# A change to a kernel

A Trainium2 kernel in raw Bass. Each change is traced through the code before it is run; then its result is given, and at the end why.

## The inputs

From the reference program:

~~~python
D_MODEL = 1024
BATCH = 1
SEQ = 512
DEPTH = 2
N_MIXERS = 4
HEAD_DIM = 64
ROPE_THETA = 10000.0
NORM_EPS = 1e-6
PLE_DIM = 256
Q_BLOCK = 128
NEG_INF = -1e30
DIFF_HEADS = D_MODEL // (2 * HEAD_DIM)
DIFF_VDIM = 2 * HEAD_DIM
DIFF_IN = 4 * DIFF_HEADS * HEAD_DIM + DIFF_HEADS * DIFF_VDIM
DIFF_OUT = DIFF_HEADS * DIFF_VDIM
DIFF_LAMBDA_STD = 0.1
NSA_HEADS = D_MODEL // HEAD_DIM
NSA_GROUPS = 4
NSA_CMP_LEN = 32
NSA_CMP_STRIDE = 16
NSA_CMP_HIDDEN = 128
NSA_SLC_BLOCK = 64
NSA_TOPN = 16
NSA_N_LOCAL = 2
NSA_WINDOW = 512
NSA_Q_CHUNK = 16
NSA_FORCE_BONUS = 1e4
NSA_IN = NSA_HEADS * HEAD_DIM + 6 * NSA_GROUPS * HEAD_DIM + 3 * NSA_HEADS
NSA_OUT = NSA_HEADS * HEAD_DIM
MOBA_HEADS = D_MODEL // HEAD_DIM
MOBA_BLOCK = 256
MOBA_TOPK = 3
MOBA_Q_CHUNK = 8
MOBA_IN = 3 * MOBA_HEADS * HEAD_DIM
MOBA_OUT = MOBA_HEADS * HEAD_DIM
DIL_PATTERNS = ((128, 1), (512, 4), (2048, 16))
DIL_HEADS = 8
DIL_Q_BLOCK = 64
DIL_IN = len(DIL_PATTERNS) * 3 * DIL_HEADS * HEAD_DIM
~~~

The reference program's inputs, by name, type and shape:

~~~text
x: float32 [1, 512, 1024]
p: float32 [2, 1, 512, 256]
positions: int32 [1, 512]
norm_gains: float32 [2, 4, 1024]
ple_norm_g: float32 [2, 1024]
ple_gate_w: float32 [2, 1024, 1024]
ple_proj_w: float32 [2, 256, 1024]
ffn_w_up: float32 [2, 1024, 5632]
ffn_conv_w: float32 [2, 3, 5632]
ffn_conv_b: float32 [2, 5632]
ffn_w_down: float32 [2, 2816, 1024]
diff_w_in: float32 [1, 1024, 3072]
diff_w_out: float32 [1, 1024, 1024]
diff_lam_q1: float32 [1, 64]
diff_lam_k1: float32 [1, 64]
diff_lam_q2: float32 [1, 64]
diff_lam_k2: float32 [1, 64]
diff_subln_g: float32 [1, 128]
nsa_w_in: float32 [1, 1024, 2608]
nsa_w_out: float32 [1, 1024, 1024]
nsa_ck_pos: float32 [1, 32, 64]
nsa_ck_w1: float32 [1, 32, 64, 128]
nsa_ck_w2: float32 [1, 128, 64]
nsa_cv_pos: float32 [1, 32, 64]
nsa_cv_w1: float32 [1, 32, 64, 128]
nsa_cv_w2: float32 [1, 128, 64]
moba_w_in: float32 [0, 1024, 3072]
moba_w_out: float32 [0, 1024, 1024]
dil_w_in: float32 [0, 1024, 4608]
dil_w_out: float32 [0, 512, 1024]
~~~

## The kernel

This version passes the check below. Parts that the changes do not touch are left out, as marked.

~~~python
from contextlib import ExitStack, contextmanager
import math
import numpy as np
import concourse.bass as bass
import concourse.mybir as mybir
F32 = mybir.dt.float32
F32R = mybir.dt.float32r
BF16 = mybir.dt.bfloat16
I32 = mybir.dt.int32
ALU = mybir.AluOpType
ACT = mybir.ActivationFunctionType
AX = mybir.AxisListType
P = 128
SEQ = 512
D = 1024
TT = SEQ // P
KT = D // P
HEAD = 64
HALF = D // 2
# ... lines 20 to 25 left out
DIFF_HEADS = D // (2 * HEAD)
LAMBDA_INIT = 0.8 - 0.6 * math.exp(-0.3 * 0)
GROUPS = 4
GHEADS = D // HEAD // GROUPS
CMP_LEN = 32
CMP_STRIDE = 16
N_CMP = (SEQ - CMP_LEN) // CMP_STRIDE + 1
N_PAD = 32
CMP_HIDDEN = 128
FF = 2816
FT = FF // P
PLE = 256
RING = 4
RAW = 2
PLAN, _at = {}, 0
# ... lines 41 to 44 left out
    PLAN[_name] = _at
# ... lines 46 to 56 left out
class Chain:
    def __init__(self, engine, sem):
        self.engine, self.sem, self.base, self.n = engine, sem, 0, 0
    def step(self, ins):
        ins.then_inc(self.sem, 1)
        self.n += 1
# ... lines 63 to 68 stand in the diff
        with self.engine.Fori(start, end) as i:
            self.base, self.n = before + per * (i - start), 0
            yield i
            assert self.n == per, (self.n, per)
        self.base, self.n = before + per * (end - start), 0
def trunk(nc, x_in, w_in, const_in, gain_in, conv_in, subln_in, lam_in, pos_in, pT_in, w1_in,
          cpos_in, w2_in, out):
    ctx = ExitStack()
    with ctx:
        def sb(name, shape, dt=F32, on=ctx):
            return on.enter_context(nc.sbuf_tensor(name, shape, dt))
        x = sb("x", [P, TT, D])
        nT_hi = sb("nT_hi", [P, KT, SEQ], F32R)
        nT_lo = sb("nT_lo", [P, KT, SEQ], F32R)
        w_raw = [sb(f"w_raw{i}", [P, D]) for i in range(RAW)]
        w_hi = [sb(f"w_hi{i}", [P, D], F32R) for i in range(RING)]
# ... lines 85 to 88 left out
        g_post = sb("g_post", [P, D])
        xn = sb("xn", [P, D])
# ... lines 91 to 99 left out
        yst = sb("yst", [P, 3, TT])
# ... lines 101 to 104 left out
        y0 = sb("y0", [P, TT, HALF])
# ... lines 106 to 119 left out
        (V, oT0_hi, oT0_lo, qT0, qT1, kT0, kT1, sh, t1, t2, pr, amix, pT, o_raw, o_nrm, o_sq) = overlay(
            ("V", [P, TT, D], F32), ("oT0_hi", [P, KT, SEQ], F32R), ("oT0_lo", [P, KT, SEQ], F32R),
            ("qT0", [P, SEQ], F32), ("qT1", [P, SEQ], F32), ("kT0", [P, SEQ], F32), ("kT1", [P, SEQ], F32),
            ("sh", [P, SEQ], F32), ("t1", [P, SEQ], F32), ("t2", [P, SEQ], F32),
            ("pr", [P, 2, 2, SEQ], F32), ("amix", [P, 2, SEQ], F32), ("pT", [P, 2, SEQ], F32),
            ("o_raw", [P, TT, P], F32), ("o_nrm", [P, TT, P], F32), ("o_sq", [P, TT, P], F32))
# ... lines 126 to 133 left out
        (oT1_hi, oT1_lo, kcmp, Vblk, gates, w1, zb, hid_k, hid_v, cpos, w2, ksh, kt1, kt2, kr) = overlay(
            *keep1, ("w1", [P, CMP_LEN, CMP_HIDDEN], F32), ("zb", [P, GROUPS, N_CMP, CMP_LEN], F32),
            ("hid_k", [P, GROUPS, N_PAD], F32), ("hid_v", [P, GROUPS, N_PAD], F32),
            ("cpos", [P, CMP_LEN], F32), ("w2", [P, 2, HEAD], F32),
            ("ksh", [HEAD, SEQ], F32), ("kt1", [HEAD, SEQ], F32), ("kt2", [HEAD, SEQ], F32),
            ("kr", [HEAD, SEQ], F32))
# ... lines 140 to 151 left out
        banks_a = ctx.enter_context(nc.psum_tensor("banks_a", [P, 4, 512], F32))
        banks_b = ctx.enter_context(nc.psum_tensor("banks_b", [P, 4, 512], F32))
        A, B = [banks_a[:, n, :] for n in range(4)], [banks_b[:, n, :] for n in range(4)]
# ... lines 155 to 171 left out
        S = {n: ctx.enter_context(nc.semaphore(n)) for n in names}
# ... lines 173 to 176 left out
        def _(sp):
            def load(u, slot, turn_):
                sp.dma_start(w_raw[slot][:, :], w_in[u]).then_inc(S[f"w_in{slot}"], 16)
# ... lines 180 to 191 left out
            for t in range(TT):
                sp.wait_ge(S["x_updated"], 4 * (3 * LAYERS - 1) + t + 1)
# ... lines 194 to 196 left out
        def _(pool):
            chain = Chain(pool, S["chain_pool"])
# ... lines 199 to 212 left out
            def o_rinv(h):
# ... lines 214 to 216 left out
                for n in range(NEWTON):
# ... lines 218 to 220 left out
                    last = pool.tensor_tensor(y, y, e, ALU.mult)
                    if n < NEWTON - 1:
                        link(last)
                last.then_inc(S["orinv_done"], 1)
# ... lines 225 to 236 left out
        def _(act):
            chain = Chain(act, S["chain_act"])
            link = chain.link
            def signal(ins, name, value):
                ins.then_inc(S[name], 1)
                act.wait_ge(S[name], value)
            def w_high(u, i=0, per=0):
                if u >= UNITS:
                    return
                if u >= RING:
                    act.wait_ge(S["units_done"], u + 1 - RING + per * i)
                act.wait_ge(S[f"w_in{u % RAW}"], 16 * (u // RAW + 1) + 16 * (per // RAW) * i)
                act.activation(w_hi[u % RING][:, :], w_raw[u % RAW][:, :], ACT.Copy).then_inc(S["w_hi_done"], 1)
            def stats(q, t):
                if q == 0:
                    act.wait_ge(S["x_in"], 16 * TT)
                else:
                    act.wait_ge(S["x_updated"], 4 * (q - 1) + t + 1)
                link(act.activation(junk[:, :], x[:, t, :], ACT.Square, accum_out=ss[:, t:t + 1]))
                signal(act.activation(std[:, t:t + 1], ss[:, t:t + 1], ACT.Sqrt, bias=eps[:, :], scale=1.0 / D),
                       "std_done", 4 * q + t + 1)
            def nT_high(q, t):
                for b in range(2):
                    act.wait_ge(S["xT_done"], 8 * q + 2 * t + b + 1)
                    signal(act.activation(nT_hi[:, 4 * b:4 * b + 4, tok(t)],
                                          B[b][:, :].rearrange("p (k n) -> p k n", k=4), ACT.Copy),
                           "nhi_done", 8 * q + 2 * t + b + 1)
            def gains(q, r):
                if q:
                    act.wait_ge(S["nlo_done"], 8 * q)
                act.dma_start(g_pre[:, :], gain_in[GAINS * (q // 3) + 2 * (q % 3), :, :]).then_inc(S["gain_in"], 16)
# ... lines 268 to 276 stand in the diff
                    link(act.activation(junk[:, 0:HALF], y0[:, t, :], ACT.Square, accum_out=yss[:, 0, t:t + 1]))
                    link(act.activation(yst[:, 0, t:t + 1], yss[:, 0, t:t + 1], ACT.Identity, bias=eps[:, :],
                                        scale=1.0 / D))
                for k in range(n // 2, n - 4):
                    w_high(U + k + RING)
                def y_std(t):
                    if t < TT - 1:
                        act.wait_ge(S["tile_done"], 3 * phase + t + 1)
                    else:
                        act.wait_ge(S["units_done"], U + n)
                    link(act.activation(junk[:, 0:HALF], A[t][:, :], ACT.Square, accum_out=yss[:, 1, t:t + 1]))
                    signal(act.activation(yst[:, 1, t:t + 1], yss[:, 1, t:t + 1], ACT.Sqrt,
                                          bias=yst[:, 0, t:t + 1], scale=1.0 / D), "ystd_done", 4 * r + t + 1)
                y_std(0)
# ... lines 291 to 302 stand in the diff
                def pair(i, p, peeled):
                    j = 2 * i + p
                    slot = (U + 2 * p) % RING
                    del slot
                    if not peeled:
                        act.wait_ge(S["hlo_done"], FT * layer + j - 1)
                    def affine(v, dst, bank):
                        act.wait_ge(S["units_done"], U + 2 * j + v + 1)
                        f = j + v * FT
                        signal(act.activation(dst, bank[:, :], ACT.Identity, bias=conv[:, bass.ds(4 * f + 3, 1)],
                                              scale=conv[:, bass.ds(4 * f + 2, 1)]),
                               "aff_done", 2 * FT * layer + 2 * j + v + 1)
                    affine(0, y0[:, p, :], A[2 * p])
                    w_high(U + RING + 2 * p, i, RING)
                    affine(1, y0[:, 2 + p, :], A[2 * p + 1])
                    act.wait_ge(S["gateconv_done"], FT * layer + j + 1)
                    signal(act.activation(y0[:, p, :], y0[:, p, :], ACT.Gelu_apprx_tanh), "gelu_done",
                           FT * layer + j + 1)
                    w_high(U + RING + 2 * p + 1, i, RING)
                    act.wait_ge(S["h_done"], FT * layer + j + 1)
                    signal(act.activation(hT_hi[:, bass.ds(j, 1), :].rearrange("p a n -> p (a n)"),
                                          y0[:, 2 + p, :], ACT.Copy), "hhi_done", FT * layer + j + 1)
# ... lines 325 to 331 left out
            def embed(layer, q, phase):
                Ua, Up, Ub = (PLAN[f"gate{layer}a"], PLAN[f"ple{layer}"], PLAN[f"gate{layer}b"])
                act.wait_ge(S["units_done"], Ua)
# ... lines 335 to 339 left out
                def sigmoid(half, t, bank):
                    signal(act.activation(sg[:, t, :], bank[t][:, :], ACT.Sigmoid), "sig_done",
# ... lines 342 to 344 left out
                for k in range(2):
                    w_high(Up + k + RING)
                def second(t):
                    if t < TT - 1:
                        act.wait_ge(S["tile_done"], 3 * phase + t + 1)
                    else:
                        act.wait_ge(S["units_done"], Ub + 4)
                    act.wait_ge(S["xhalf_done"], 4 * layer + t + 1)
                    sigmoid(1, t, B)
                if layer == LAYERS - 1:
                    for t in range(TT):
                        second(t)
# ... lines 357 to 375 stand in the diff
            act.dma_start(pos_i[:, :], pos_in).then_inc(S["pos_in"], 16)
            act.dma_start(lam_v[:, :, :], lam_in).then_inc(S["lamv_in"], 16)
            act.dma_start(subg[:, :], subln_in).then_inc(S["sub_in"], 16)
            act.dma_start(conv[:, :], conv_in[0, :, :]).then_inc(S["conv_in"], 16)
            act.wait_ge(S["consts_ready"], 4)
            stats(0, 0)
            w_high(0)
            stats(0, 1)
            w_high(1)
            nT_high(0, 0)
            stats(0, 2)
            w_high(2)
            nT_high(0, 1)
            stats(0, 3)
            w_high(3)
# ... lines 391 to 430 left out
            def head(h, p, first=False, last=False, i=0, per=0, u=0):
# ... lines 432 to 440 left out
                if not last:
                    w_high(u, i, per)
# ... lines 443 to 445 left out
                if not last:
                    w_high(u + 1, i, per)
                p_turned(h, 3)
            UH = PLAN["qk"] + RING
            w_high(UH)
            w_high(UH + 1)
            act.wait_ge(S["lam_ready"], 1)
            head(0, 0, first=True, u=UH + 2)
            with chain.loop(0, (DIFF_HEADS - 2) // 2, 2) as i:
                for p in range(2):
# ... lines 456 to 464 stand in the diff
            gains(3, 2)
            act.dma_start(conv[:, :], conv_in[1, :, :]).then_inc(S["conv_in"], 16)
            embed(0, 3, 2)
            act.dma_start(w1[:, :, :], w1_in).then_inc(S["cmpw_in"], 16)
# ... lines 469 to 471 left out
            for k in range(GROUPS + 1):
                w_high(PLAN["cmp"] + RING + k)
            act.wait_ge(S["units_done"], PLAN["branch"] + 1)
            signal(act.activation(gates[:, :, :], B[2][:, 0:TT * 48].rearrange("p (t n) -> p t n", t=TT), ACT.Sigmoid),
# ... lines 476 to 488 left out
            def goT_high(pair):
                act.wait_ge(S["goT_done"], pair + 1)
                signal(act.activation(oT1_hi[:, bass.ds(pair, 1), :].rearrange("p a n -> p (a n)"),
                                      A[2][:, :], ACT.Copy), "goThi_done", pair + 1)
            def group(g, first, i=0, u=0, per=0):
                def step(h, qt):
                    return 16 * g + 4 * h + qt
                def gexps(h, qt):
                    n = (qt + 1) * P
                    for c in range(2):
                        act.wait_ge(S["gnegmax_done"], step(h, qt) + 1)
                        if not (first and h == 0 and qt < 2):
                            act.wait_ge(S["gT_done"], 2 * step(h, qt) - 2)
# ... lines 502 to 505 left out
                def gp_turned(h, qt):
                    n = (qt + 1) * P
                    act.wait_ge(S["gT_done"], 2 * step(h, qt) + 1)
                    if not (first and h == 0 and qt < 2):
                        act.wait_ge(S["gpv_done"], step(h, qt) - 1)
# ... lines 511 to 552 left out
        def _(dve):
            chain = Chain(dve, S["chain_dve"])
            link = chain.link
            def signal(ins, name, value):
                ins.then_inc(S[name], 1)
                dve.wait_ge(S[name], value)
            def prepare(q, t):
                if t:
                    dve.wait_ge(S["xT_done"], 8 * q + 2 * t)
                else:
                    dve.wait_ge(S["gain_in"], 16 * (q + 1))
                dve.wait_ge(S["std_done"], 4 * q + t + 1)
                link(dve.reciprocal(rinv[:, t:t + 1], std[:, t:t + 1]))
                signal(dve.scalar_tensor_tensor(xn[:, :], x[:, t, :], rinv[:, t:t + 1], g_pre[:, :], ALU.mult,
                                                ALU.mult), "xn_done", 4 * q + t + 1)
            def nT_low(q, t):
                for b in range(2):
                    dve.wait_ge(S["nhi_done"], 8 * q + 2 * t + b + 1)
                    signal(dve.tensor_tensor(nT_lo[:, 4 * b:4 * b + 4, tok(t)],
                                             B[b][:, :].rearrange("p (k n) -> p k n", k=4),
                                             nT_hi[:, 4 * b:4 * b + 4, tok(t)].bitcast(F32), ALU.subtract),
                           "nlo_done", 8 * q + 2 * t + b + 1)
            def output_norm(r, phase, name, n, q):
                U = PLAN[name]
                dve.wait_ge(S["units_done"], U + n // 2)
                for t in range(TT):
# ... lines 579 to 594 stand in the diff
                    update(t)
                    nT_low(q, t - 1)
                    prepare(q, t)
                nT_low(q, TT - 1)
            def rope(bank, dst, name, value, rows=slice(0, P), tmp=None):
                s_, a_, b_ = tmp
                chain.step(dve.tensor_tensor(a_, bank[rows, :], cosT[rows, :], ALU.mult))
                link(dve.stream_shuffle(s_, bank[rows, :], [(n + 16) % 32 for n in range(32)]))
                link(dve.tensor_tensor(b_, s_, sinT[rows, :], ALU.mult))
                signal(dve.tensor_tensor(dst, a_, b_, ALU.add), name, value)
            def mlp(layer, name):
                U = PLAN[name]
                del U
                def pair(i, p):
                    j = 2 * i + p
                    def taps(v, dst, bank):
                        f = j + v * FT
                        dve.wait_ge(S["aff_done"], 2 * FT * layer + 2 * j + v + 1)
                        link(dve.scalar_tensor_tensor(dst[:, 1:SEQ], bank[:, 0:SEQ - 1], conv[:, bass.ds(4 * f + 1, 1)],
                                                      dst[:, 1:SEQ], ALU.mult, ALU.add))
                        last = dve.scalar_tensor_tensor(dst[:, 2:SEQ], bank[:, 0:SEQ - 2], conv[:, bass.ds(4 * f, 1)],
                                                        dst[:, 2:SEQ], ALU.mult, ALU.add)
                        signal(last, ("gateconv_done", "conv_done")[v], FT * layer + j + 1)
                    taps(0, y0[:, p, :], A[2 * p])
                    taps(1, y0[:, 2 + p, :], A[2 * p + 1])
                    dve.wait_ge(S["gelu_done"], FT * layer + j + 1)
                    signal(dve.tensor_tensor(y0[:, 2 + p, :], y0[:, 2 + p, :], y0[:, p, :], ALU.mult), "h_done",
                           FT * layer + j + 1)
                    dve.wait_ge(S["hhi_done"], FT * layer + j + 1)
                    signal(dve.tensor_tensor(hT_lo[:, bass.ds(j, 1), :].rearrange("p a n -> p (a n)"), y0[:, 2 + p, :],
                                             hT_hi[:, bass.ds(j, 1), :].rearrange("p a n -> p (a n)").bitcast(F32),
                                             ALU.subtract), "hlo_done", FT * layer + j + 1)
# ... lines 627 to 630 left out
            def embed(layer, q, phase):
# ... lines 632 to 635 left out
                dve.wait_ge(S["units_done"], Up + 1)
                for t in range(TT):
                    dve.wait_ge(S["sig_done"], 8 * layer + t + 1)
                    link(dve.tensor_tensor(sg[:, t, :], sg[:, t, :], B[t][:, :], ALU.mult))
                    signal(dve.tensor_tensor(x[:, t, 0:HALF], x[:, t, 0:HALF], sg[:, t, :], ALU.add), "xhalf_done",
                           4 * layer + t + 1)
                dve.wait_ge(S["units_done"], Up + 2)
                def second(t):
                    dve.wait_ge(S["sig_done"], 8 * layer + 4 + t + 1)
                    link(dve.tensor_tensor(sg[:, t, :], sg[:, t, :], A[t][:, :], ALU.mult))
                    signal(dve.tensor_tensor(x[:, t, HALF:D], x[:, t, HALF:D], sg[:, t, :], ALU.add), "x_updated",
                           4 * phase + t + 1)
                if layer == LAYERS - 1:
                    for t in range(TT):
                        second(t)
# ... lines 651 to 666 stand in the diff
            dve.tensor_copy(ident_b[:, :], const[:, C_IDENT:C_IDENT + P]).then_inc(S["consts_ready"], 1)
            dve.tensor_copy(causal_b[:, :], const[:, C_CAUSAL:C_CAUSAL + P]).then_inc(S["consts_ready"], 1)
            dve.wait_ge(S["consts_ready"], 4)
            prepare(0, 0)
            prepare(0, 1)
            nT_low(0, 0)
            prepare(0, 2)
            nT_low(0, 1)
            prepare(0, 3)
            nT_low(0, 2)
            nT_low(0, 3)
            dve.wait_ge(S["pos_in"], 16)
            link(dve.tensor_copy(ang[:, :], pos_i[:, :]))
            link(dve.tensor_scalar(ang[:, :], ang[:, :], const[:, C_INV:C_INV + 1], None, ALU.mult))
# ... lines 681 to 701 left out
            for half in range(2):
                dve.wait_ge(S["units_done"], PLAN["v"] + 4 * (half + 1))
# ... lines 704 to 706 left out
            def maxima(h, qt, scores, negmax, step):
                n = (qt + 1) * P
                dve.wait_ge(S[scores], 2 * step + 2)
# ... lines 710 to 745 left out
            def head_rope(h, p, k):
                dve.wait_ge(S["units_done"], PLAN["qk"] + 2 * h + k + 1)
# ... lines 748 to 785 left out
            for g in range(GROUPS):
                dve.wait_ge(S["units_done"], PLAN["cmp"] + g + 1)
# ... lines 788 to 802 left out
            def goT_low(pair):
                dve.wait_ge(S["goThi_done"], pair + 1)
# ... lines 805 to 808 left out
            def group(g, first):
                def step(h, qt):
                    return 16 * g + 4 * h + qt
                U = PLAN["group"]
# ... lines 813 to 817 left out
                def gp_turned(h, qt):
                    n = (qt + 1) * P
                    dve.wait_ge(S["gT_done"], 2 * step(h, qt) + 2)
                    signal(dve.tensor_copy(gpT[:, qt % 2, 1, 0:n], A[3][:, 0:n]), "gpTv_done", step(h, qt) + 1)
                def post(h):
# ... lines 823 to 826 left out
                    dve.wait_ge(S["gpv_done"], step(h, TT - 1) + 1)
                    og4 = og[:, :, :].rearrange("p t (b n) -> p b t n", b=2)
                    for c in range(2):
                        ins = dve.tensor_tensor(og4[:, c, :, :], A[c].rearrange("p (t n) -> p t n", t=TT)[:, :, 0:HEAD],
# ... lines 831 to 837 left out
                for n, dst in enumerate((KK, Qa[0], Qa[1])):
                    dve.wait_ge(S["units_done"], U + 4 * g + (n + 1))
# ... lines 840 to 853 left out
                def blocks():
# ... lines 855 to 857 left out
                    dve.wait_ge(chain.sem, chain.base + chain.n)
                    signal(dve.tensor_reduce(cst[:, 1, :], pc[:, :, :, :].rearrange(flat), AX.X, ALU.add), "cp_done",
                           g + 1)
                def blocks_out():
# ... lines 862 to 868 left out
                    dve.wait_ge(chain.sem, chain.base + chain.n)
# ... lines 870 to 893 left out
            output_norm(2, 3, "out1", 8, 4)
            mlp(1, "up1")
            output_norm(3, 4, "down1", FT, 5)
            embed(1, None, 5)
        @block.tensor
        def _(pe):
            def weights(u, u0=None):
                pe.wait_ge(S["w_lo_done"], u)
            def transpose(dst, src):
                return pe.matmul(dst, src, ident[:, :], start=True, stop=True, is_transpose=True)
            def transposes(q, t):
                pe.wait_ge(S["xn_done"], 4 * q + t + 1)
                if t:
                    pe.wait_ge(S["nlo_done"], 8 * q + 2 * t)
                for b in range(2):
# ... lines 909 to 923 stand in the diff
                    w = (w_hi, w_lo, w_hi)[pas][slot]
                    a = (lhs_hi, lhs_hi, lhs_lo)[pas]
                    m = pe.matmul(bank[:, :], a[:, kk, tok(t)], w[:, c * HALF:(c + 1) * HALF],
                                  start=(kk, pas) == (0, 0), stop=(kk, pas) == (n_k - 1, 2))
                return m
            def by_unit(U, units, banks, lhs_hi, lhs_lo, n_k, before=None):
                for n in units:
# ... lines 931 to 987 stand in the diff
                    for t in range(TT):
                        if half:
                            pe.wait_ge(S["sig_done"], 8 * layer + t + 1)
                        for c in range(2):
                            m = tokens(banks[t], (Up + half) % RING, c, pe_hi, pe_lo, c, t, 2)
# ... lines 993 to 1008 stand in the diff
            pe.wait_ge(S["nlo_done"], 8)
            by_unit(PLAN["v"], range(4), A, nT_hi, nT_lo, KT)
            by_unit(PLAN["v"], range(4, 8), B, nT_hi, nT_lo, KT)
            def project(h, part, p, U0):
                k = part // 3
                if part % 3 == 0:
                    pe.wait_ge(S["w_lo_done"], PLAN["qk"] + 2 * h + k + 1)
                    if not (isinstance(h, int) and h == 0):
                        pe.wait_ge(S["rope_done"], 2 * h + k - 1)
                m = features(A[k], (PLAN["qk"] + 2 * p + k) % RING, nT_hi, nT_lo, part % 3)
                if part % 3 == 2:
                    m.then_inc(S["units_done"], 1)
# ... lines 1021 to 1046 left out
            def turn_o(h):
                pe.wait_ge(S["onrm_done"], h + 1)
                for t in range(TT):
                    m = transpose(A[2][:, tok(t)], o_nrm[:, t, :])
                m.then_inc(S["oT_done"], 1)
            def head(h, p, first=False, last=False):
# ... lines 1053 to 1068 left out
                if not first:
                    turn_o(h - 1)
                    pe.wait_ge(S["oTlo_done"], h)
# ... lines 1072 to 1077 left out
            for part in range(6):
                project(0, part, 0, None)
            pe.wait_ge(S["v_done"], 8)
            head(0, 0, first=True)
            with pe.Fori(0, (DIFF_HEADS - 2) // 2) as i:
# ... lines 1083 to 1099 stand in the diff
            for t in range(TT):
                for k in range(KT):
                    for pas in range(3):
                        w = (w_hi, w_lo, w_hi)[pas][slot]
                        a = (nT_hi, nT_hi, nT_lo)[pas]
                        m = pe.matmul(B[2][:, 48 * t:48 * t + 48], a[:, k, tok(t)], w[:, k * P:k * P + 48],
                                      start=(k, pas) == (0, 0), stop=(k, pas) == (KT - 1, 2))
            m.then_inc(S["units_done"], 1)
            pe.wait_ge(S["cmpw_in"], 48)
            pe.wait_ge(S["zb_done"], 4 * GROUPS)
            for el in range(CMP_LEN):
                for kv in range(2):
                    rows = slice(HEAD * kv, HEAD * kv + HEAD)
                    m = pe.matmul(B[kv][:, 0:GROUPS * N_CMP], w1[rows, el, :], zb[rows, :, :, el],
# ... lines 1114 to 1117 left out
            pe.matmul(B[3][0:HEAD, 0:P], w2[:, 0, :], hid_k[:, :, :].rearrange("p g n -> p (g n)"), start=True,
                      stop=True).then_inc(S["kv_done"], 1)
            for g in range(GROUPS):
                m = pe.matmul(B[3][0:N_PAD, P + HEAD * g:P + HEAD * g + HEAD], hid_v[:, g, :], w2[:, 1, :],
                              start=True, stop=True)
            m.then_inc(S["kv_done"], 1)
            pe.wait_ge(S["kvc_done"], GHEADS)
            def gturn_o(pair):
                pe.wait_ge(S["opair_done"], 2 * pair + 2)
# ... lines 1127 to 1133 stand in the diff
                U = PLAN["group"]
                for n in range(4):
                    weights(4 * g + (U + n + 1))
                    if n < 2 and not first:
                        pe.wait_ge(S["gprobs_done"], 32 * g)
# ... lines 1139 to 1144 stand in the diff
                for t in range(TT):
                    for h in range(GHEADS):
                        q = (Qa, Qx)[h % 2][h // 2]
                        m = pe.matmul(A[1][:, (t * GHEADS + h) * N_PAD:(t * GHEADS + h + 1) * N_PAD],
                                      q[0:HEAD, tok(t)], kcmp[:, bass.ds(g, 1), :].rearrange("p a n -> p (a n)"),
# ... lines 1150 to 1155 left out
                def cturn():
                    pe.wait_ge(S["cp_done"], g + 1)
                    pe.wait_ge(S["gpTv_done"], step(0, 1) + 1)
# ... lines 1159 to 1161 left out
                def cvalues():
                    pe.wait_ge(S["cpTc_done"], g + 1)
                    pe.wait_ge(S["gpTa_done"], step(0, 2) + 1)
                    pe.wait_ge(S["gpTv_done"], step(0, 2) + 1)
# ... lines 1166 to 1169 left out
                def gscores(h, qt):
# ... lines 1171 to 1173 left out
                    else:
                        pe.wait_ge(S["gprobs_done"], 2 * step(h, qt) - 2)
# ... lines 1176 to 1182 left out
                def gturn(h, qt):
                    pe.wait_ge(S["gprobs_done"], 2 * step(h, qt) + 2)
                    if not (first and h == 0 and qt == 0):
                        pe.wait_ge(S["gpTa_done"], step(h, qt))
                        pe.wait_ge(S["gpTv_done"], step(h, qt))
# ... lines 1188 to 1191 left out
                def gvalues(h, qt):
                    pe.wait_ge(S["gpTa_done"], step(h, qt) + 1)
                    pe.wait_ge(S["gpTv_done"], step(h, qt) + 1)
# ... lines 1195 to 1209 left out
                for n, (h, qt) in enumerate(seq):
# ... lines 1211 to 1216 left out
                        cturn()
                        pe.wait_ge(S["cpTc_done"], g + 1)
                    if n == 2:
                        cvalues()
                        pe.wait_ge(S["oc_done"], 2 * g + 2)
# ... lines 1222 to 1233 stand in the diff
def by_features(w):
    k, n = w.shape
    return w.reshape(k // P, P, n // P, P).transpose(2, 1, 0, 3).reshape(n // P, P, D)
def by_tokens(w):
    k = w.shape[0]
    return w.reshape(k // (2 * P), 2, P, 2, HALF).transpose(3, 0, 2, 1, 4).reshape(-1, P, D)
# ... lines 1240 to 1242 left out
def pack(i):
    H = 2 * DIFF_HEADS * HEAD
    dw = i["diff_w_in"][0]
    units = [by_tokens(dw[:, 2 * H:])]
    q, k = by_features(rotary(dw[:, :H])), by_features(rotary(dw[:, H:2 * H]))
    units.append(np.stack([q, k], 1).reshape(-1, P, D))
# ... lines 1249 to 1251 left out
    part = {n: nw[:, at[j]:at[j + 1]] for j, n in enumerate(("kc", "vc", "ks", "vs", "kw", "vw"))}
    for n in ("kc", "ks", "kw"):
        part[n] = rotary(part[n])
    pair = lambda a, b, g: np.concatenate([part[a][:, g * HEAD:(g + 1) * HEAD], part[b][:, g * HEAD:(g + 1) * HEAD]], 1)
    for layer in range(LAYERS):
# ... lines 1257 to 1271 left out
def constants():
# ... lines 1273 to 1280 left out
    last = np.arange(N_PAD) * CMP_STRIDE + CMP_LEN - 1
# ... lines 1282 to 1314 left out
~~~

## The check

Each version is built for the chip and then run in the instruction-level simulator with its race detector on. The run must end, and the outputs must be finite and agree with the reference within bounds. A version can fail by a data race, a semaphore race, a deadlock, NaN or inf, wrong values, a read of memory that it has not written, or a refusal by the build. The simulator fills memory that was never written with NaN and refuses most reads of bytes that still belong to an earlier tile.

## Change 1, to the kernel above

~~~diff
--- before.py
+++ after.py
@@ -63,6 +63,8 @@
     def link(self, ins):
         self.step(ins)
         self.engine.wait_ge(self.sem, self.base + self.n)
+    def wait(self, last):
+        self.engine.wait_ge(self.sem, self.base + self.n - last)
     @contextmanager
     def loop(self, start, end, per):
         before = self.base + self.n
@@ -268,9 +270,9 @@
                 if r is not None:
                     act.dma_start(g_post[:, :], gain_in[GAINS * (r // 2) + 1 + 2 * (r % 2), :, :])\
                         .then_inc(S["gpost_in"], 16)
-            def output_norm(r, phase, name, n, q):
+            def output_norm(r, phase, name, n, q, asked=0):
                 U = PLAN[name]
-                for k in range(n // 2):
+                for k in range(asked, n // 2):
                     w_high(U + k + RING)
                 for t in range(TT):
                     act.wait_ge(S["y0_done"], 4 * r + t + 1)
@@ -291,12 +293,13 @@
                 stats(q, 0)
                 for t in range(1, TT):
                     y_std(t)
+                    if t >= 2:
+                        w_high(U + n + 2 * (t - 2))
                     nT_high(q, t - 1)
+                    if t == 2:
+                        w_high(U + n + 1)
                     stats(q, t)
-                w_high(U + n)
-                w_high(U + n + 1)
                 nT_high(q, TT - 1)
-                w_high(U + n + 2)
                 w_high(U + n + 3)
             def mlp(layer, name):
                 U = PLAN[name]
@@ -357,19 +360,15 @@
                     return
                 second(0)
                 stats(q, 0)
-                second(1)
-                stats(q, 1)
-                second(2)
-                nT_high(q, 0)
-                stats(q, 2)
-                second(3)
-                nT_high(q, 1)
-                stats(q, 3)
-                w_high(Ub + 4)
-                w_high(Ub + 5)
-                nT_high(q, 2)
-                w_high(Ub + 6)
-                nT_high(q, 3)
+                for t in range(1, TT):
+                    second(t)
+                    if t >= 2:
+                        w_high(Ub + 2 * t)
+                    nT_high(q, t - 1)
+                    if t == 2:
+                        w_high(Ub + 5)
+                    stats(q, t)
+                nT_high(q, TT - 1)
                 w_high(Ub + 7)
             act.dma_start(const[:, :], const_in).then_inc(S["consts_in"], 16)
             gains(0, 0)
@@ -456,9 +455,10 @@
                     head(2 * i + (p + 1), (p + 1) % 2, i=i, per=4, u=UH + 4 + 2 * p)
             head(DIFF_HEADS - 1, 1, last=True)
             o_out(DIFF_HEADS - 1)
+            w_high(PLAN["out0"] + RING)
             oT_high(DIFF_HEADS - 1)
             gains(1, None)
-            output_norm(0, 0, "out0", 8, 1)
+            output_norm(0, 0, "out0", 8, 1, asked=1)
             gains(2, 1)
             mlp(0, "up0")
             output_norm(1, 1, "down0", FT, 2)
@@ -579,16 +579,18 @@
                     signal(dve.tensor_copy(y0[:, t, :], B[t][:, :]), "y0_done", 4 * r + t + 1)
                 dve.wait_ge(S["gpost_in"], 16 * (r + 1))
                 def update(t):
-                    if t:
-                        dve.wait_ge(S["xT_done"], 8 * q + 2 * t)
                     dve.wait_ge(S["ystd_done"], 4 * r + t + 1)
                     link(dve.reciprocal(yst[:, 2, t:t + 1], yst[:, 1, t:t + 1]))
-                    link(dve.scalar_tensor_tensor(xn[:, 0:HALF], y0[:, t, :], yst[:, 2, t:t + 1],
-                                                  g_post[:, 0:HALF], ALU.mult, ALU.mult))
-                    link(dve.scalar_tensor_tensor(xn[:, HALF:D], A[t][:, :], yst[:, 2, t:t + 1],
-                                                  g_post[:, HALF:D], ALU.mult, ALU.mult))
-                    signal(dve.tensor_tensor(x[:, t, :], x[:, t, :], xn[:, :], ALU.add), "x_updated",
-                           4 * phase + t + 1)
+                    halves = (y0[:, t, :], slice(0, HALF)), (A[t], slice(HALF, D))
+                    for y, cols in halves:
+                        chain.step(dve.scalar_tensor_tensor(y, y, yst[:, 2, t:t + 1], g_post[:, cols], ALU.mult,
+                                                            ALU.mult))
+                    chain.wait(1)
+                    chain.step(dve.tensor_tensor(x[:, t, 0:HALF], x[:, t, 0:HALF], y0[:, t, :], ALU.add))
+                    chain.wait(1)
+                    dve.tensor_tensor(x[:, t, HALF:D], x[:, t, HALF:D], A[t], ALU.add).then_inc(S["x_updated"], 1)
+                    chain.wait(0)
+                    dve.wait_ge(S["x_updated"], 4 * phase + t + 1)
                 update(0)
                 prepare(q, 0)
                 for t in range(1, TT):
@@ -651,16 +653,11 @@
                     return
                 second(0)
                 prepare(q, 0)
-                second(1)
-                prepare(q, 1)
-                nT_low(q, 0)
-                second(2)
-                prepare(q, 2)
-                nT_low(q, 1)
-                second(3)
-                prepare(q, 3)
-                nT_low(q, 2)
-                nT_low(q, 3)
+                for t in range(1, TT):
+                    second(t)
+                    nT_low(q, t - 1)
+                    prepare(q, t)
+                nT_low(q, TT - 1)
             dve.memset(eps[:, :], EPS).then_inc(S["consts_ready"], 1)
             dve.wait_ge(S["consts_in"], 16)
             dve.tensor_copy(ident[:, :], const[:, C_IDENT:C_IDENT + P]).then_inc(S["consts_ready"], 1)
@@ -909,15 +906,15 @@
                     for k in range(4):
                         m = transpose(B[b][:, k * P:(k + 1) * P], xn[:, (4 * b + k) * P:(4 * b + k + 1) * P])
                     m.then_inc(S["xT_done"], 1)
-            def features(bank, slot, rhs_hi, rhs_lo, part=None, n_k=KT):
-                steps = [(k, pas) for k in range(n_k) for pas in range(3)]
+            def features(bank, slot, rhs_hi, rhs_lo, part=None, cols=slice(0, SEQ)):
+                steps = [(k, pas) for k in range(KT) for pas in range(3)]
                 if part is not None:
                     steps = steps[8 * part:8 * part + 8]
                 for k, pas in steps:
                     w = (w_hi, w_hi, w_lo)[pas][slot]
                     r = (rhs_hi, rhs_lo, rhs_hi)[pas]
-                    m = pe.matmul(bank[:, :], w[:, k * P:(k + 1) * P], r[:, k, :], start=(k, pas) == (0, 0),
-                                  stop=(k, pas) == (n_k - 1, 2))
+                    m = pe.matmul(bank[:, cols], w[:, k * P:(k + 1) * P], r[:, k, cols], start=(k, pas) == (0, 0),
+                                  stop=(k, pas) == (KT - 1, 2))
                 return m
             def tokens(bank, slot, c, lhs_hi, lhs_lo, kk, t, n_k):
                 for pas in range(3):
@@ -931,57 +928,71 @@
                     weights(U + n + 1)
                     if before:
                         before(n)
-                    for c in range(2):
-                        kk = 2 * n + c - (n_k if 2 * n >= n_k else 0)
-                        for t in range(TT):
-                            m = tokens(banks[t], (U + n) % RING, c, lhs_hi, lhs_lo, kk, t, n_k)
-                    m.then_inc(S["units_done"], 1)
-            def by_tile(U, units, banks, lhs_hi, lhs_lo, n_k, between, free=None):
+                    of_tiles(U, n, range(TT), banks, lhs_hi, lhs_lo, n_k).then_inc(S["units_done"], 1)
+            def of_tiles(U, n, tiles, banks, lhs_hi, lhs_lo, n_k):
+                for c in range(2):
+                    kk = 2 * n + c - (n_k if 2 * n >= n_k else 0)
+                    for t in tiles:
+                        m = tokens(banks[t], (U + n) % RING, c, lhs_hi, lhs_lo, kk, t, n_k)
+                return m
+            def by_tile(U, units, banks, lhs_hi, lhs_lo, n_k, within, free=None):
                 weights(U + units[-1] + 1)
                 for t in range(TT):
                     if free:
                         free(t)
                     for n in units:
-                        for c in range(2):
-                            kk = 2 * n + c - (n_k if 2 * n >= n_k else 0)
-                            m = tokens(banks[t], (U + n) % RING, c, lhs_hi, lhs_lo, kk, t, n_k)
+                        if n == units[2]:
+                            within(t)
+                        m = of_tiles(U, n, (t,), banks, lhs_hi, lhs_lo, n_k)
                         if t == TT - 1:
                             m.then_inc(S["units_done"], 1)
                     if t < TT - 1:
                         m.then_inc(S["tile_done"], 1)
-                    between(t)
+            def cross(U, q, part):
+                pe.wait_ge(S["nlo_done"], 8 * q + 4)
+                weights(U + 1)
+                part(0, 0)
+                transposes(q, 2)
+                weights(U + 2)
+                part(1, 0)
+                transposes(q, 3)
+                weights(U + 3)
+                part(2, 0)
+                pe.wait_ge(S["nlo_done"], 8 * q + 8)
+                for n in range(3):
+                    part(n, 1).then_inc(S["units_done"], 1)
+            def feature_part(U):
+                return lambda n, m: features(A[n], (U + n) % RING, nT_hi, nT_lo, cols=slice(256 * m, 256 * m + 256))
+            def feature_start(U, q):
+                cross(U, q, feature_part(U))
+                weights(U + 4)
+                features(A[3], (U + 3) % RING, nT_hi, nT_lo).then_inc(S["units_done"], 1)
             def output(U, n, q, lhs_hi, lhs_lo, n_k, r, before=None):
                 by_unit(U, range(n // 2), B, lhs_hi, lhs_lo, n_k, before)
                 by_unit(U, range(n // 2, n - 4), A, lhs_hi, lhs_lo, n_k)
-                def between(t):
-                    if t == 1:
-                        pe.wait_ge(S["y0_done"], 4 * r + 4)
-                    if t:
-                        transposes(q, t - 1)
-                by_tile(U, range(n - 4, n), A, lhs_hi, lhs_lo, n_k, between)
-                transposes(q, TT - 1)
+                def within(t):
+                    if t >= 2:
+                        if t == 2:
+                            pe.wait_ge(S["y0_done"], 4 * r + 4)
+                        transposes(q, t - 2)
+                by_tile(U, range(n - 4, n), A, lhs_hi, lhs_lo, n_k, within)
             def mlp(layer, name, q):
                 U = PLAN[name]
-                pe.wait_ge(S["nlo_done"], 8 * q + 8)
-                def pair(i, p, peeled):
-                    if not peeled:
-                        pe.wait_ge(S["conv_done"], FT * layer + 2 * i + (p - 1))
-                    for v in range(2):
-                        weights(U + (2 * p + v + 1) + 4 * i)
-                        features(A[2 * p + v], (U + 2 * p + v) % RING, nT_hi, nT_lo).then_inc(S["units_done"], 1)
-                for p in range(2):
-                    pair(0, p, True)
+                feature_start(U, q)
                 with pe.Fori(1, FT // 2) as i:
                     for p in range(2):
-                        pair(i, p, False)
+                        pe.wait_ge(S["conv_done"], FT * layer + 2 * i + (p - 1))
+                        for v in range(2):
+                            weights(U + (2 * p + v + 1) + 4 * i)
+                            features(A[2 * p + v], (U + 2 * p + v) % RING, nT_hi, nT_lo).then_inc(S["units_done"], 1)
             def down(layer, name, q, r):
                 def hidden(n):
                     pe.wait_ge(S["hlo_done"], FT * layer + min(2 * n + 2, FT))
                 output(PLAN[name], FT, q, hT_hi, hT_lo, FT, r, hidden)
             def embed(layer, q, after_q):
                 Ua, Up, Ub = PLAN[f"gate{layer}a"], PLAN[f"ple{layer}"], PLAN[f"gate{layer}b"]
-                pe.wait_ge(S["nlo_done"], 8 * after_q + 8)
-                by_unit(Ua, range(4), A, nT_hi, nT_lo, KT)
+                cross(Ua, after_q, lambda n, m: of_tiles(Ua, n, (2 * m, 2 * m + 1), A, nT_hi, nT_lo, KT))
+                by_unit(Ua, (3,), A, nT_hi, nT_lo, KT)
                 pe.wait_ge(S["pelo_done"], layer + 1)
                 for half, banks in enumerate((B, A)):
                     weights(Up + half + 1)
@@ -993,16 +1004,12 @@
                     m.then_inc(S["units_done"], 1)
                 def free(t):
                     pe.wait_ge(S["xhalf_done"], 4 * layer + t + 1)
-                def between(t):
-                    if q is None:
-                        return
-                    if t == 2:
-                        pe.wait_ge(S["sig_done"], 8 * layer + 6)
-                        transposes(q, 0)
-                    if t == 3:
-                        for n in range(1, TT):
-                            transposes(q, n)
-                by_tile(Ub - 4, range(4, 8), B, nT_hi, nT_lo, KT, between, free)
+                def within(t):
+                    if q is not None and t >= 2:
+                        if t == 2:
+                            pe.wait_ge(S["sig_done"], 8 * layer + 6)
+                        transposes(q, t - 2)
+                by_tile(Ub - 4, range(4, 8), B, nT_hi, nT_lo, KT, within, free)
             pe.wait_ge(S["consts_ready"], 4)
             for t in range(TT):
                 transposes(0, t)
@@ -1083,17 +1090,16 @@
                 for p in range(2):
                     head(2 * i + (p + 1), (p + 1) % 2)
             head(DIFF_HEADS - 1, 1, last=True)
-            turn_o(DIFF_HEADS - 1)
-            pe.wait_ge(S["oTlo_done"], DIFF_HEADS)
-            output(PLAN["out0"], 8, 1, oT0_hi, oT0_lo, KT, 0)
+            def last_head(n):
+                if n == 2:
+                    turn_o(DIFF_HEADS - 1)
+                if n == 3:
+                    pe.wait_ge(S["oTlo_done"], DIFF_HEADS)
+            output(PLAN["out0"], 8, 1, oT0_hi, oT0_lo, KT, 0, last_head)
             mlp(0, "up0", 1)
             down(0, "down0", 2, 1)
             embed(0, 3, 2)
-            pe.wait_ge(S["nlo_done"], 8 * 3 + 8)
-            U = PLAN["cmp"]
-            for g in range(GROUPS):
-                weights(U + g + 1)
-                features(A[g], (U + g) % RING, nT_hi, nT_lo).then_inc(S["units_done"], 1)
+            feature_start(PLAN["cmp"], 3)
             U = PLAN["branch"]
             weights(U + 1)
             slot = U % RING
@@ -1127,7 +1133,6 @@
                 for t in range(TT):
                     m = transpose(A[2][:, tok(t)], opair[:, t, :])
                 m.then_inc(S["goT_done"], 1)
-                pe.wait_ge(S["goTlo_done"], pair + 1)
             def group(g, first):
                 def step(h, qt):
                     return 16 * g + 4 * h + qt
@@ -1139,6 +1144,7 @@
                     features(B[n], (U + n) % RING, nT_hi, nT_lo).then_inc(S["units_done"], 1)
                     if n == 1 and not first:
                         gturn_o(2 * g - 1)
+                        pe.wait_ge(S["goTlo_done"], 2 * g)
                 pe.wait_ge(S["gqx_done"], 2 * g + 2)
                 if not first:
                     pe.wait_ge(S["oread_done"], 8 * g)
@@ -1222,12 +1228,17 @@
                     if (h, qt) == (2, 2):
                         pe.wait_ge(S["gpTa_done"], step(2, 2) + 1)
                         gturn_o(2 * g)
+                        pe.wait_ge(S["goTlo_done"], 2 * g + 1)
                 gvalues(*seq[-1])
             group(0, True)
             with pe.Fori(1, GROUPS) as g:
                 group(g, False)
-            gturn_o(2 * GROUPS - 1)
-            output(PLAN["out1"], 8, 4, oT1_hi, oT1_lo, KT, 2)
+            def last_pair(n):
+                if n == 1:
+                    gturn_o(2 * GROUPS - 1)
+                if n == 3:
+                    pe.wait_ge(S["goTlo_done"], 2 * GROUPS)
+            output(PLAN["out1"], 8, 4, oT1_hi, oT1_lo, KT, 2, last_pair)
             mlp(1, "up1", 4)
             down(1, "down1", 5, 3)
             embed(1, None, 5)
~~~

### Trace

1. Hunks in order.
- `Chain.wait(last)`: waits on the chain count less `last`.
- ACT `output_norm`: new `asked`; `w_high(U+n..U+n+3)` moved between `nT_high` and `stats`.
- ACT `embed`: same new order, `w_high(Ub+4..7)`.
- ACT after the last head: `w_high(PLAN["out0"] + RING)` before `oT_high`.
- DVE `update`: scales y0 and bank A[t] in place; no xn, no `xT_done` wait.
- DVE `embed`: `nT_low(q,t-1)` before `prepare(q,t)`.
- PE: `features` gains `cols`; new `of_tiles`, `cross`, `feature_start`; `within` replaces `between`; `mlp`, `embed`, cmp use them.
- PE: `turn_o(7)` and `gturn_o(7)` move into the first units of `output`; the `goTlo_done` wait moves to the callers.

2. `update`. With n chain steps before the products, the two leave n+2. `chain.wait(1)` awaits n+1, so the y0 product is done before the first add. That add makes n+3, and `chain.wait(1)` awaits n+2, the A[t] product. Could another increment meet these waits? Only DVE steps this chain, and the Trainium skill's PSUM page calls the VectorE queue strict FIFO, so the counts arrive in that order.

3. Does `x_updated`, attached only to the second add, cover the first add for ACT's `stats`? Both adds run on that FIFO and the increment fires on the later one's completion. Before DVE itself reads x in `prepare`, `chain.wait(0)` and the `x_updated` wait cover both. What remains is whether the detector accepts in-order completion for two unlinked vector instructions; `wait(1)` needs the same property.

4. Operand legality: the product reads A[t] (PSUM), a [P,1] scalar and g_post, and writes fp32 to PSUM. The add has one PSUM input. Both are allowed. ACT's squares of y0[t] and A[t] precede `ystd_done`, which DVE awaits before writing. PE is then filling A[t+1], another bank.

5. xn is now written only by `prepare`, which awaits `xT_done` 8q+2t for t>0. For t=0 it awaits `gain_in`, and that DMA follows `nlo_done` 8q, so the previous norm's transposes were consumed.

6. `output` tail, n=8, units 4..7. Tiles 0 and 1 carry no transposes. Tile 2, before unit 6, awaits `y0_done` 4r+4 and runs transposes(q,0) into B[0], B[1]. It needs `xn_done` 4q+1, from tile 0's statistics. Tile 3 runs units 4 and 5, signalling each, then transposes(q,1), needing xn 4q+2 and nlo 8q+2.
ACT at t=1 runs y_std(1), nT_high(0), stats(1), all fed by tiles 0..2. At t=2 `w_high(U+8)` needs `units_done` U+5, given by unit 4 of tile 3 before `within(3)`. nT_high(1) follows transposes(q,1). `w_high(U+9)` needs U+6, given by unit 5, also earlier. No cycle appears.
At t=3 come w_high(U+10), nT_high(2), stats(3), nT_high(3), then w_high(U+11). The order stays sequential.

7. DVE in the same stretch: update(1), nT_low(0), prepare(1) awaiting xT 8q+2; update(2) precedes nT_low(1), so stats(2) is fed. PE's transposes(q,2) needs nlo 8q+4 and xn 4q+3. It runs in `cross` after part(0,0), whose weights unit U+8 is requested before stats(2). transposes(q,3) needs nT_low(2), after update(3) and ACT's w_high(U+10); that unit's slot is free at U+7. The chain advances.

8. Can `cross` overwrite A too early? part(0,0) waits for nlo 8q+4, which follows update(2), so A[0] is consumed. For features, A[1] is written after transposes(q,2), A[2] after transposes(q,3), whose xn follows update(3). For gate units, part(·,0) writes A[0], A[1], and A[2], A[3] wait for nlo 8q+8.

9. Written bits: features fills A[n] columns 0:256, then opens 256:512 with start=True. The skill's PSUM rule is that bits of the whole bank clear but data stays. The first half has already finished accumulating, so nothing is lost. No group in that bank is open across the clear. Gate tiles keep one accumulation per bank, with kk=0 starting once: cross takes units 0..2 for tiles (0,1), then (2,3), and `by_unit` takes unit 3.

10. nT reads: part(n,0) reads columns 0:256, complete at nlo 8q+4, while ACT and DVE write later columns. part(n,1) follows nlo 8q+8.

11. `embed` tail. Units 4..7 with U=Ub-4 give kk 0..7. within(2) awaits sig 8·layer+6, so B[0] and B[1] are consumed before transposes(q,0); tiles 2, 3 use B[2], B[3]. `w_high(Ub+4)` and `(Ub+5)` need Ub+1, Ub+2, both given in tile 3 before within(3). nT tile 0 is overwritten after tile 0 has been used, tile 1 likewise. t=3 asks Ub+6, the end Ub+7. DVE's second(2) precedes nT_low(1), so A[0..1] are read before cmp's cross; A[2], A[3] follow second(3). With layer 1, q is None and nothing is transposed.

12. out0. Head 7 awaited `oTlo_done` 7, so kk 0..6 exist. Units 0..2 use kk 0..5; unit 3 uses 6, 7 after `oTlo_done` 8. turn_o(7) writes A[2]. The loop's last request is UH+15 = out0+3, so weights suffice for units 0..3. ACT's `w_high(out0+4)` needs unit 0 only, which comes before turn_o(7), and `o_out(7)` is ahead of it: no cycle. `asked=1` then requests 5..7.

13. Units 0 and 1 now write B[0..3] before `onrm_done` 8. Do the last head's value sums sit in B unread? Those banks are named only in left-out lines, so it is undecided; printed lines place projections in A[0], A[1] and the turn in A[2].

14. out1. Pair 6 is awaited at (2,2) with 2g+1 = 7, so units 0..2 have pairs 0..5, and unit 3 waits for 8. The last gvalues awaits gpTa and gpTv, so A[2] is free for gturn_o(7). Value sums are read from A[c] in `post`; B holds none in printed lines. A is rewritten only after goTlo 8, which follows opair 16. The in-group calls keep their waits: 2g and 2g+1.

15. Other callers: `project` passes `part` positionally, 24 steps in thirds, unchanged. mlp's loop retains the conv wait, and `feature_start` covers units 0..3 with slots U..U+3.

16. No printed line yields a fault. The riskiest access is `stats` reading x's first half on an `x_updated` given by the second add, closed by strict FIFO on VectorE. The unseen bank of step 13 is second. The forecast is a pass.

Verdict before the run: it passes the check (chance of passing: 71 in 100).

### Result

The version passed the check.

## Why change 1 passed

A near version deadlocked:

~~~text
DeadlockException: Deadlock detected!
simulate(): machine quiescent with 44 timeline(s) still parked — deadlock:
  core 0 I-10132: parked on SemWait { wait: SyncWait { sync_type: semaphore, id: 111, ant_name: Some("w_lo_done"), wait_mode: sem_ge_reg, wait_value: None, wait_reg: Some("SP_tmp_65") }, receive_overhead_ns: 0 }
  core 0 I-320: parked on SemWait { wait: SyncWait { sync_type: semaphore, id: 110, ant_name: Some("w_hi_done"), wait_mode: sem_ge_reg, wait_value: None, wait_reg: Some("Pool_tmp_317") }, receive_overhead_ns: 35 }
[cut]
~~~

From that version to this one (the hunks that bear on the fault; 2 others are left out):

~~~diff
--- before.py
+++ after.py
@@ -292,14 +294,11 @@
                 for t in range(1, TT):
                     y_std(t)
-                    if t == TT - 1:
-                        nT_high(q, 1)
-                        w_high(U + n + 2)
+                    if t >= 2:
+                        w_high(U + n + 2 * (t - 2))
+                    nT_high(q, t - 1)
+                    if t == 2:
+                        w_high(U + n + 1)
                     stats(q, t)
-                    if t == 2:
-                        nT_high(q, 0)
-                        w_high(U + n)
-                        w_high(U + n + 1)
-                nT_high(q, 2)
-                nT_high(q, 3)
+                nT_high(q, TT - 1)
                 w_high(U + n + 3)
             def mlp(layer, name):
@@ -362,17 +361,13 @@
                 second(0)
                 stats(q, 0)
-                second(1)
-                stats(q, 1)
-                second(2)
-                stats(q, 2)
-                nT_high(q, 0)
-                w_high(Ub + 4)
-                w_high(Ub + 5)
-                second(3)
-                nT_high(q, 1)
-                w_high(Ub + 6)
-                stats(q, 3)
-                nT_high(q, 2)
-                nT_high(q, 3)
+                for t in range(1, TT):
+                    second(t)
+                    if t >= 2:
+                        w_high(Ub + 2 * t)
+                    nT_high(q, t - 1)
+                    if t == 2:
+                        w_high(Ub + 5)
+                    stats(q, t)
+                nT_high(q, TT - 1)
                 w_high(Ub + 7)
             act.dma_start(const[:, :], const_in).then_inc(S["consts_in"], 16)
@@ -585,24 +580,23 @@
                 dve.wait_ge(S["gpost_in"], 16 * (r + 1))
                 def update(t):
-                    if t:
-                        dve.wait_ge(S["xT_done"], 8 * q + 2 * t)
                     dve.wait_ge(S["ystd_done"], 4 * r + t + 1)
                     link(dve.reciprocal(yst[:, 2, t:t + 1], yst[:, 1, t:t + 1]))
-                    link(dve.scalar_tensor_tensor(xn[:, 0:HALF], y0[:, t, :], yst[:, 2, t:t + 1],
-                                                  g_post[:, 0:HALF], ALU.mult, ALU.mult))
-                    link(dve.scalar_tensor_tensor(xn[:, HALF:D], A[t][:, :], yst[:, 2, t:t + 1],
-                                                  g_post[:, HALF:D], ALU.mult, ALU.mult))
-                    signal(dve.tensor_tensor(x[:, t, :], x[:, t, :], xn[:, :], ALU.add), "x_updated",
-                           4 * phase + t + 1)
+                    halves = (y0[:, t, :], slice(0, HALF)), (A[t], slice(HALF, D))
+                    for y, cols in halves:
+                        chain.step(dve.scalar_tensor_tensor(y, y, yst[:, 2, t:t + 1], g_post[:, cols], ALU.mult,
+                                                            ALU.mult))
+                    chain.wait(1)
+                    chain.step(dve.tensor_tensor(x[:, t, 0:HALF], x[:, t, 0:HALF], y0[:, t, :], ALU.add))
+                    chain.wait(1)
+                    dve.tensor_tensor(x[:, t, HALF:D], x[:, t, HALF:D], A[t], ALU.add).then_inc(S["x_updated"], 1)
+                    chain.wait(0)
+                    dve.wait_ge(S["x_updated"], 4 * phase + t + 1)
                 update(0)
                 prepare(q, 0)
-                update(1)
-                prepare(q, 1)
-                for t in range(2, TT):
+                for t in range(1, TT):
                     update(t)
-                    nT_low(q, t - 2)
+                    nT_low(q, t - 1)
                     prepare(q, t)
-                nT_low(q, 2)
-                nT_low(q, 3)
+                nT_low(q, TT - 1)
             def rope(bank, dst, name, value, rows=slice(0, P), tmp=None):
                 s_, a_, b_ = tmp
~~~

Change 1 could most easily have broken in the handshake between `transposes` on PE and the tail of `output_norm`.

PE runs `transposes(q, 1)` only after `pe.wait_ge(S["nlo_done"], 8 * q + 2 * t)`, which is 8q+2, so `nT_low(q, 0)` must come first. Here DVE runs `nT_low(q, t - 1)` straight after `update(t)`, `update` no longer waits for `xT_done`, and ACT runs `nT_high(q, t - 1)` before `stats(q, t)`.

The near version put `update(2)`, with its `xT_done` 8q+4 wait, ahead of `nT_low(q, 0)`. `transposes(q, 1)` supplies 8q+4 but needs 8q+2, so DVE and PE wait on each other. ACT stays in `stats(q, 2)`, before `w_high(U + n)`; Pool's parked `w_hi_done` wait and the `w_lo_done` wait likely follow from that. The message names no pair, so the cycle comes from the code.

In the near `embed`, ACT ran `stats(q, 2)` before `nT_high(q, 0)`. The near `embed` on DVE is not printed; if it ran `nT_low(q, 0)` before `second(2)`, as the kernel before change 1 and this version do, that was a second cycle, not run alone.

The old wait was safe in the kernel before change 1, because `nT_low(q, 0)` stood before `update(2)`.

Rule, from the code: a wait must not precede, on its own engine, work that its producer awaits.

On a chip. No chip run of this version is shown, and a pass in the simulator leaves that open.

The trace in hindsight. Steps 6 and 7 decided it: they run the three queues through the tail and place `nT_high(0)` before `stats(1)` and `nT_low(0)` before `prepare(1)`, so both come before `update(2)` and `stats(2)`. Step 1 notes the dropped `xT_done` wait and step 5 shows why `xn` no longer needs it; neither says that the wait, if kept, could close a cycle. Step 1 is false in saying that `w_high(U+n..U+n+3)` moved between `nT_high` and `stats`: only `w_high(U + n + 1)` stands there, `U + n` and `U + n + 2` come before `nT_high`, and `U + n + 3` stays at the end, as step 6 has it.

Step 4 is false in "PE is then filling A[t+1]": there are four banks, so no A[4] exists at t=3, and PE may be further ahead for smaller t. What protects the next write of A[0] is the `nlo_done` 8q+4 wait in `cross`.

Step 3 rests on completion order inferred from a FIFO queue. The pass settles that, and step 13's unseen use of B, for the simulator only. Steps 12 to 14 lean partly on left-out lines.

To carry over. When transposes and norm steps are re-staggered across engines, check for each tile that no engine waits for a transpose before issuing the `nT_high` or `nT_low` which that transpose itself awaits.
